# A change to a kernel

A Trainium2 kernel in raw Bass. Each change is traced through the code before it is run; then its result is given, and at the end why.

## The inputs

From the reference program:

~~~python
D_MODEL = 1024
BATCH = 1
SEQ = 1024
DEPTH = 1
GLA_HEADS = 4
GLA_DK = 64
GLA_DV = 128
GLA_GATE_RANK = 16
GLA_GATE_TAU = 16.0
GLA_CHUNK = 64
DIFF_HEADS = 4
DIFF_DK = 64
DIFF_DV = 2 * DIFF_DK
ROPE_DIM = DIFF_DK // 4
ROPE_THETA = 500000.0
Q_BLOCK = 128
MIX_WIDTH = GLA_HEADS * GLA_DV + DIFF_HEADS * DIFF_DV
IN_SPLITS = [
    GLA_HEADS * GLA_DK,
    GLA_HEADS * GLA_DK,
    GLA_HEADS * GLA_DV,
    GLA_GATE_RANK,
    GLA_HEADS * GLA_DV,
    2 * DIFF_HEADS * DIFF_DK,
    2 * DIFF_HEADS * DIFF_DK,
    DIFF_HEADS * DIFF_DV,
]
IN_WIDTH = int(sum(IN_SPLITS))
SPLIT_IDX = [int(v) for v in np.cumsum(IN_SPLITS)[:-1]]
PEER_HEADS = 8
PEER_NKEYS = 128
PEER_EXPERTS = PEER_NKEYS * PEER_NKEYS
PEER_QDIM = 256
PEER_TOPK = 16
PEER_TOKEN_BLOCK = 128
RMS_EPS = 1e-6
kernel_name = "hymba_gla_diffattn_peer_block"
_drawn_inputs = setup_inputs
def setup_inputs(seed: int = 0) -> dict:
    key = jax.random.key(seed)
    ks = jax.random.split(key, 24)
    f32 = jnp.float32
    L, D = DEPTH, D_MODEL
    nrm = lambda k, shape, sc: jax.random.normal(k, shape, f32) * sc
    x = jax.random.normal(ks[0], (BATCH, SEQ, D), f32)
    offsets = jax.random.randint(ks[1], (BATCH, 1), 0, 4096, dtype=jnp.int32)
    positions = (jnp.arange(SEQ, dtype=jnp.int32)[None, :] + offsets).astype(jnp.int32)
    return {
        "x": x,
        "positions": positions,
        "g_mix": 1.0 + nrm(ks[2], (L, D), 0.1),
        "w_in": nrm(ks[3], (L, D, IN_WIDTH), D ** -0.5),
        "w_gla_gate": nrm(ks[4], (L, GLA_GATE_RANK, GLA_HEADS * GLA_DK), GLA_GATE_RANK ** -0.5),
        "b_gla_gate": nrm(ks[5], (L, GLA_HEADS * GLA_DK), 0.1),
        "g_gla_out": 1.0 + nrm(ks[6], (L, GLA_DV), 0.1),
        "g_q": 1.0 + nrm(ks[7], (L, DIFF_DK), 0.1),
        "g_k": 1.0 + nrm(ks[8], (L, DIFF_DK), 0.1),
        "lambda_q1": nrm(ks[9], (L, DIFF_DK), 0.1),
        "lambda_k1": nrm(ks[10], (L, DIFF_DK), 0.1),
        "lambda_q2": nrm(ks[11], (L, DIFF_DK), 0.1),
        "lambda_k2": nrm(ks[12], (L, DIFF_DK), 0.1),
        "g_diff_sub": 1.0 + nrm(ks[13], (L, DIFF_DV), 0.1),
        "w_out": nrm(ks[14], (L, MIX_WIDTH, D), MIX_WIDTH ** -0.5),
        "g_ffn": 1.0 + nrm(ks[15], (L, D), 0.1),
        "w_peer_q": nrm(ks[16], (L, D, PEER_HEADS * PEER_QDIM), D ** -0.5),
        "peer_sub_keys": nrm(ks[17], (L, PEER_HEADS, 2, PEER_NKEYS, PEER_QDIM // 2), (PEER_QDIM // 2) ** -0.5),
        "peer_u": nrm(ks[18], (L, PEER_EXPERTS, D), D ** -0.5),
        "peer_v": nrm(ks[19], (L, PEER_EXPERTS, D), 0.5),
    }
def setup_inputs(seed=0):
    import zlib
    import numpy as np
    out = dict(_drawn_inputs(seed))
    spreads = {}
    factors = {'lambda_q1': 2.794, 'lambda_k1': 5.286}
    for name, (base, spread) in spreads.items():
        noise = np.random.default_rng([zlib.crc32(name.encode()), seed]).standard_normal(out[name].shape)
        drawn = base * np.exp(spread * noise) if base else spread * noise
        out[name] = __import__('jax').numpy.asarray(drawn.astype(out[name].dtype))
    for name, factor in factors.items():
        out[name] = (out[name] * factor).astype(out[name].dtype)
    return out
~~~

## The kernel

This version passes the check below. Parts that the changes do not touch are left out, as marked.

~~~python
import itertools
from contextlib import ExitStack
import numpy as np
import concourse.bass as bass
from concourse import mybir
F32 = mybir.dt.float32
F16 = mybir.dt.float16
BF16 = mybir.dt.bfloat16
I32 = mybir.dt.int32
U32 = mybir.dt.uint32
ALU = mybir.AluOpType
ACT = mybir.ActivationFunctionType
AX = mybir.AxisListType
P = 128
SEQ = 1024
D = 1024
KT = D // P
NT = SEQ // P
HALF = 512
GLA_H, GLA_DK, GLA_DV, GLA_RANK, GLA_TAU, CHUNK = 4, 64, 128, 16, 16.0, 64
# ... lines 21 to 26 left out
PEER_H, NKEYS, QDIM, TOPK = 8, 128, 256, 16
PICKS = PEER_H * TOPK
NS = 2
ND = NT - NS
DSEQ = ND * P
DHALF = DSEQ // 2
# ... lines 33 to 35 left out
BASE = 64
# ... lines 37 to 41 left out
    def step(self, ins):
        self.n += 1
        ins.then_inc(self.sem, 1)
# ... lines 45 to 49 left out
class Space:
# ... lines 51 to 54 left out
    def ps(self, name, shape, dt=F32):
        return self.ctx.enter_context(self.nc.psum_tensor(f"{self.tag}_{name}", shape, dt))
# ... lines 57 to 61 left out
class Constants:
    def __init__(self, nc, io, T, S):
        self.nc, self.io, self.T = nc, io, T
# ... lines 65 to 84 left out
        nc, io, T = self.nc, self.io, self.T
# ... lines 86 to 89 left out
        nc, io, T = self.nc, self.io, self.T
# ... lines 91 to 101 left out
        nc, T = self.nc, self.T
# ... lines 103 to 110 left out
        c.step(nc.gpsimd.affine_select(out=T.ident[:], in_=T.ident[:], compare_op=ALU.not_equal, fill=1.0,
                                       base=0, pattern=[[-1, P]], channel_multiplier=1))
        c.step(nc.gpsimd.affine_select(out=T.causal[:], in_=T.causal[:], compare_op=ALU.is_ge, fill=-1e30,
                                       base=0, pattern=[[-1, P]], channel_multiplier=1))
        c.step(nc.gpsimd.affine_select(out=T.tri[:], in_=T.tri[:], compare_op=ALU.is_ge, fill=0.0,
                                       base=0, pattern=[[1, P]], channel_multiplier=-1))
# ... lines 117 to 120 left out
        nc, T = self.nc, self.T
        dve.wait_ge(self.gain_loaded, 16)
        nc.vector.tensor_scalar(T.g_mix[:], T.g_mix[:], S_W, None, ALU.mult).then_inc(self.gain_ready, 1)
    def tables(self, dve):
        nc, T = self.nc, self.T
# ... lines 126 to 139 left out
        for part in (c1, c2, c3):
            c.link(nc.vector.scalar_tensor_tensor(flat, self.turns[:], -part, flat, ALU.mult, ALU.add))
# ... lines 142 to 152 left out
        nc, T = self.nc, self.T
# ... lines 154 to 158 left out
        nc, T = self.nc, self.T
# ... lines 160 to 163 left out
def split_mm(pe, out, a_hi, a_lo, b_hi, b_lo, first, last):
    pe.matmul(out, a_hi, b_hi, start=first, stop=False)
    pe.matmul(out, a_hi, b_lo, start=False, stop=False)
    return pe.matmul(out, a_lo, b_hi, start=False, stop=last)
COLS = [("qk", 0, 512), ("ga", 1024, GLA_RANK), ("gv", 512, 512), ("gr", 1040, 512), ("dq", 1552, 512),
        ("dk", 2064, 512), ("dv", 2576, 512)]
GA_T = SEQ // 4
# ... lines 171 to 181 left out
def project_in(nc, io, T):
    KVR = 4
    with ExitStack() as ctx:
        S = Space(nc, ctx, "a")
# ... lines 186 to 190 left out
        w_in = S.sb("w_in", [P, 2, 2, HALF])
        w_hi = S.sb("w_hi", [P, 2, KT, HALF], F16)
        w_lo = S.sb("w_lo", [P, 2, KT, HALF], F16)
        sq = S.sb("sq", [P, 2, HALF])
# ... lines 195 to 198 left out
        acc = [S.ps(f"acc{b}", [P, HALF]) for b in range(3)]
        spare = S.ps("spare", [P, HALF])
        turned = [S.ps(f"turned{b}", [P, KT, P]) for b in range(2)]
# ... lines 202 to 271 left out
        o_n = flat_cum[:, 0:2 * HALF].rearrange("p (b h v) -> p b h v", b=2, h=GLA_H)
        act_gla = gla_out(T)
        four = [gate[n // 2][:, n % 2 * HALF:(n % 2 + 1) * HALF] for n in range(4)]
# ... lines 275 to 330 left out
        def _(act):
# ... lines 332 to 389 left out
            for half in range(2):
                if half:
                    const.sines(act)
                for j in range(4):
                    r = 4 * half + j
                    act.wait_ge(acc_full, r + 1)
                    nc.scalar.activation(T.gqk[:, j, half * HALF:(half + 1) * HALF], acc[r % 3][:], ACT.Copy,
# ... lines 397 to 444 left out
        def _(dve):
# ... lines 446 to 459 left out
            def rope(x, c):
# ... lines 461 to 463 left out
                tmp = [x_in[:, 2 + n // 2, n % 2 * HALF:(n % 2 + 1) * HALF].rearrange(
# ... lines 465 to 520 left out
            def norms(t):
# ... lines 522 to 525 left out
                for h in range(GLA_H):
                    cols = slice(h * GLA_DV, (h + 1) * GLA_DV)
                    last = nc.vector.scalar_tensor_tensor(o_n[:, t % 2, h, :], o_s[:, t % 2, cols], oss[:, t, h:h + 1],
                                                          T.gr[:, t, cols], ALU.mult, ALU.mult)
# ... lines 530 to 537 left out
            for t in range(NT):
                dve.wait_ge(hi_done, t + 1)
                toks = slice(t * P, (t + 1) * P)
                nc.vector.scalar_tensor_tensor(T.act_lo[:, :, toks], turned[t % 2][:], S_ACT, T.act_hi[:, :, toks],
# ... lines 542 to 611 left out
        def _(pe):
# ... lines 613 to 640 left out
            def scores(t):
# ... lines 642 to 646 left out
                for h in range(GLA_H):
                    r = slice((h % 2) * GLA_DK, (h % 2 + 1) * GLA_DK)
                    toks = slice(t * P, (t + 1) * P)
                    last = pe.matmul(att[h % 2][:, h // 2, :], T.gqk[r, 2 + h // 2, toks], T.gqk[r, h // 2, toks],
                                     start=True, stop=True)
                last.then_inc(att_done, 1)
            def outputs(t):
                pe.wait_ge(masked, t + 1)
                if t:
                    pe.wait_ge(o_free, t)
                for h in range(GLA_H):
                    r = slice((h % 2) * GLA_DK, (h % 2 + 1) * GLA_DK)
                    last = pe.matmul(o[h % 2][:, h // 2, :], att_m[:, t % 2, h, :], T.gv[:, t, h * GLA_DV:(h + 1) * GLA_DV],
                                     start=True, stop=False)
                    for c in range(2):
                        toks = slice(t * P + c * CHUNK, t * P + (c + 1) * CHUNK)
                        last = pe.matmul(o[h % 2][c * CHUNK:(c + 1) * CHUNK, h // 2, :], T.gqk[r, h // 2, toks],
                                         state[r, 2 * t + c, h // 2, :], start=False, stop=True)
                last.then_inc(o_done, 1)
# ... lines 666 to 679 left out
            for half in range(2):
                if half:
                    pe.wait_ge(lo_done, NT)
                toks = slice(half * HALF, (half + 1) * HALF)
                for j in range(4):
# ... lines 685 to 687 left out
                    for k in range(KT):
                        last = split_mm(pe, acc[r % 3][:], w_hi[:, 0, k, j * P:(j + 1) * P],
                                        w_lo[:, 0, k, j * P:(j + 1) * P], T.act_hi[:, k, toks], T.act_lo[:, k, toks],
# ... lines 691 to 696 left out
            for r in range(4):
                n = first_result[1] + r
                pe.wait_ge(acc_free, BASE + n - 2)
                toks = slice(r * GA_T, (r + 1) * GA_T)
                for k in range(KT):
                    last = split_mm(pe, acc[n % 3][0:GLA_RANK, 0:GA_T], w_hi[:, 1, k, 0:GLA_RANK],
                                    w_lo[:, 1, k, 0:GLA_RANK], T.act_hi[:, k, toks], T.act_lo[:, k, toks],
                                    k == 0, k == KT - 1)
                last.then_inc(acc_full, 1)
            for c in range(2, len(COLS)):
                pe.wait_ge(w_lo_done, PIECES * (c + 1))
                for t in range(NT):
# ... lines 709 to 711 left out
                    toks = slice(t * P, (t + 1) * P)
                    for k in range(KT):
                        last = split_mm(pe, acc[n % 3][:], T.act_hi[:, k, toks], T.act_lo[:, k, toks],
# ... lines 715 to 724 left out
                    for n in tile_of(slot, OUTPUTS):
                        outputs(n)
                    for n in tile_of(slot, TURNS_O):
                        turn_output(n)
                if COLS[c][0] == "gv":
                    pe.wait_ge(acc_free, BASE + first_result[2])
                    for ct in range(2):
                        for half in range(2):
                            toks = slice(half * HALF, (half + 1) * HALF)
                            last = pe.matmul(gate[ct][:, toks], T.w_gate[:, ct * P:(ct + 1) * P], ga[:, toks],
# ... lines 735 to 739 left out
def tile_at(step, first):
    b, off = divmod(step - first, DIFF_H)
# ... lines 742 to 754 left out
def diff_attention(nc, io, T):
    SCALE = DIFF_DK ** -0.5
    with ExitStack() as ctx:
        S = Space(nc, ctx, "d")
# ... lines 759 to 771 left out
        ring = [S.ps(f"ring{b}", [P, SEQ]) for b in range(3)]
        a_ps = S.ps("a_ps", [P, HALF])
        o = S.ps("o", [P, DIFF_DV])
# ... lines 775 to 777 left out
        def qk_of(b, n):
            return ring[buffers["qk", b][0]][:, n * HALF:(n + 1) * HALF].rearrange("p (h t) -> p h t", h=DIFF_H)
        def turned_of(b):
            return ring[buffers["turn", b][0]][:, 0:HALF].rearrange("p (h t) -> p h t", h=DIFF_H)
# ... lines 782 to 828 left out
        def _(pe):
            pe.wait_ge(mask_ready, 2)
            def take(*what):
# ... lines 832 to 834 left out
                elif had and had[0] == "qk":
                    pe.wait_ge(qk_lo, 2 * had[1] + 2)
                elif had:
# ... lines 838 to 844 left out
            def scores(u, m):
# ... lines 846 to 852 left out
                for k0 in range(0, keys, HALF):
                    k1 = min(keys, k0 + HALF)
                    toks = slice(b * P, (b + 1) * P)
                    split_mm(pe, sc[:, k0:k1], q_hi[r, h, toks], q_lo[r, h, toks], k_hi[r, h, k0:k1],
# ... lines 857 to 948 left out
        def _(dve):
            c = Chain(dve, vec_step)
            def qk_low(b):
                toks = slice(b * P, (b + 1) * P)
                for n, (hi, lo) in enumerate(((q_hi, q_lo), (k_hi, k_lo))):
                    dve.wait_ge(qk_hi, 2 * b + n + 1)
                    nc.vector.scalar_tensor_tensor(lo[:, :, toks], qk_of(b, n), S_ACT, hi[:, :, toks], ALU.mult,
# ... lines 956 to 985 left out
            def turned_lo(b):
                dve.wait_ge(hi_done, b + 1)
                toks = slice(b * P, (b + 1) * P)
                nc.vector.scalar_tensor_tensor(T.act_lo[:, DIFF_H:2 * DIFF_H, toks], turned_of(b), T.g_sub[:, 0:1],
                                               T.act_hi[:, DIFF_H:2 * DIFF_H, toks], ALU.mult,
# ... lines 991 to 1006 left out
def project_out(nc, io, T):
    with ExitStack() as ctx:
        S = Space(nc, ctx, "o")
# ... lines 1010 to 1013 left out
        def normed_tile(t):
            return T.xs[:, t, :] if t < NS else xs[:, t % 2, :]
# ... lines 1016 to 1018 left out
        acc = [S.ps(f"acc{b}", [P, D]) for b in range(2)]
        turned = [S.ps(f"turned{b}", [P, KT, P]) for b in range(2)]
# ... lines 1021 to 1054 left out
        def _(pe):
            def project(t):
                if t >= 2:
                    pe.wait_ge(h_done, t - 1)
                toks = slice(t * P, (t + 1) * P)
                for k in range(KT):
                    if t == 0:
                        pe.wait_ge(w_lo_done, k + 1)
                    for half in range(2):
                        cols = slice(half * HALF, (half + 1) * HALF)
                        last = split_mm(pe, acc[t % 2][:, cols], T.act_hi[:, k, toks], T.act_lo[:, k, toks],
                                        w_hi[:, k, cols], w_lo[:, k, cols], k == 0, k == KT - 1)
# ... lines 1067 to 1095 left out
        def _(dve):
# ... lines 1097 to 1101 left out
            for t in range(NT + 1):
# ... lines 1103 to 1112 left out
                if t:
                    dve.wait_ge(hi_done, t)
                    toks = slice((t - 1) * P, t * P)
                    nc.vector.scalar_tensor_tensor(T.act_lo[:, :, toks], turned[(t - 1) % 2][:], S_ACT,
                                                   T.act_hi[:, :, toks], ALU.mult, ALU.subtract).then_inc(lo_done, 1)
S_U = 64.0
EARLY_R = 2
EARLY_S = 4
EARLY_RING = 2
ROWS = 5
SPREAD_JOBS = 0
BLOCK = 64
NBLOCK = DSEQ // BLOCK
# ... lines 1126 to 1128 left out
N_RETRIEVE = sum(HEAD_TILES)
N_EARLY = N_RETRIEVE + EARLY_S * NBLOCK
class EarlyTiles:
    def __init__(self, nc, io, T, S, ring, first, count):
        self.nc, self.T, self.ring = nc, T, ring
        rows = io.peer_u[0, first * P:(first + count) * P, :]
        self.u_rows = rows.rearrange("(c b p) d -> c b p d", b=ring, p=P)
        self.kept_rows = T.kept[first * P:(first + count) * P, :].rearrange("(c b p) t -> c b p t", b=ring, p=P)
# ... lines 1137 to 1141 left out
        self.u_ps = S.ps("u_ps", [P, KT, P])
        self.hid = [S.ps(f"hid{b}", [P, HALF])[:, 0:DHALF] for b in range(2)]
# ... lines 1144 to 1147 left out
        self.u_lo_done = S.sem("u_lo_done")
        self.hid_done = S.sem("hid_done")
        self.gelu_done = S.sem("gelu_done")
# ... lines 1151 to 1153 left out
    def prime_scalar(self, act):
        act.sem_inc(self.u_all_done, BASE)
        act.sem_inc(self.gelu_done, BASE)
        for b in range(self.ring):
            act.sem_inc(self.kept[b], BASE)
    def prime_gpsimd(self, pool):
        pool.sem_inc(self.u_lo_done, BASE)
    def load(self, sp, c, b, again=True):
# ... lines 1162 to 1164 left out
    def keep(self, queue, c, b):
        queue.wait_ge(self.gelu_done, BASE + 2 * (c * self.ring + b) + 2)
# ... lines 1167 to 1170 left out
    def turn(self, pe, c, b):
        pe.wait_ge(self.u_loaded[b], c * 16 + 16)
        pe.wait_ge(self.u_all_done, BASE + c * self.ring + b)
        for k in range(KT):
            last = pe.transpose(self.u_ps[:, k, :], self.u_in[b][:, k * P:(k + 1) * P], self.T.ident[:])
        last.then_inc(self.u_turned, 1)
    def split(self, act, c, b):
# ... lines 1178 to 1180 left out
        self.nc.scalar.activation(self.u_hi[b][:], self.u_ps[:], ACT.Copy, scale=S_U).then_inc(self.u_hi_done, 1)
        act.wait_ge(self.u_lo_done, BASE + n)
        self.nc.scalar.activation(self.u_all[:], self.u_ps[:], ACT.Copy, scale=S_U).then_inc(self.u_all_done, 1)
    def low(self, pool, c, b):
# ... lines 1185 to 1187 left out
        self.nc.gpsimd.tensor_tensor(self.u_lo[b][:], self.u_all[:], self.u_hi[b][:],
                                     ALU.subtract).then_inc(self.u_lo_done, 1)
    def hidden(self, pe, c, b, half):
        n = c * self.ring + b
        if half == 0:
            pe.wait_ge(self.u_lo_done, BASE + n + 1)
        pe.wait_ge(self.gelu_done, BASE + 2 * (n - 1) + half + 1)
        toks = slice(NS * P + half * DHALF, NS * P + (half + 1) * DHALF)
        for k in range(KT):
            last = split_mm(pe, self.hid[half], self.u_hi[b][:, k, :], self.u_lo[b][:, k, :],
                            self.T.act_hi[:, k, toks], self.T.act_lo[:, k, toks], k == 0, k == KT - 1)
        last.then_inc(self.hid_done, 1)
    def gelu(self, act, c, b, half):
# ... lines 1201 to 1204 left out
        self.nc.scalar.activation(self.gel[b][:, half * DHALF:(half + 1) * DHALF], self.hid[half], ACT.Gelu,
                                  scale=1.0 / (S_U * S_ACT)).then_inc(self.gelu_done, 1)
# ... lines 1207 to 1210 left out
def retrieve(nc, io, T):
    with ExitStack() as ctx:
        S = Space(nc, ctx, "r")
# ... lines 1214 to 1229 left out
        part = S.sb("part", [P, 2, NT * TOPK], U32)
# ... lines 1231 to 1240 left out
        bank = [S.ps(f"bank{r}", [P, 4, NKEYS]) for r in range(4)]
# ... lines 1242 to 1286 left out
        def _(pe):
            E.prime_tensor(pe)
            def queries(h, slot, first=False, sets=(0, 1)):
                pe.wait_ge(w_lo_done, h + 1)
                for m, half in ((m, half) for m in sets for half in range(2)):
                    r = 2 * m + half
                    if first:
# ... lines 1294 to 1296 left out
                    toks, cols = slice(half * HALF, (half + 1) * HALF), slice(m * P, (m + 1) * P)
                    for k in range(KT):
                        last = split_mm(pe, bank[r][:].rearrange("p a b -> p (a b)"), w_hi[slot][:, k, cols],
                                        w_lo[slot][:, k, cols], T.act_hi[:, k, toks], T.act_lo[:, k, toks],
# ... lines 1301 to 1315 left out
            for m in range(2):
                queries(0, 0, first=True, sets=(m,))
# ... lines 1318 to 1331 left out
            for n in range(3):
                for g in range(2):
# ... lines 1334 to 1336 left out
                    for j in range(ND // 2):
                        last = pe.transpose(bank[r % 4][:, j, :], picked[n][:, NS + ND // 2 * g + j, :], T.ident[:])
                    last.then_inc(all_turned, 1)
        @block.scalar
        def _(act):
# ... lines 1342 to 1347 left out
            def queries_out(h, sets=(0, 1)):
                for m, half in ((m, half) for m in sets for half in range(2)):
                    r = 2 * m + half
                    act.wait_ge(q_done, 4 * h + r + 1)
                    nc.scalar.activation(q_t[:, m, half * HALF:(half + 1) * HALF],
                                         bank[r][:].rearrange("p a b -> p (a b)"), ACT.Copy,
                                         scale=UNSCALE).then_inc(q_out, 1)
            def scores_out(h, first=False, sets=(0, 1)):
                if not first:
# ... lines 1357 to 1370 left out
            for m in range(2):
                queries_out(0, sets=(m,))
                scores_out(0, first=True, sets=(m,))
# ... lines 1374 to 1390 left out
            for r in range(6):
                act.wait_ge(all_turned, r + 1)
                n, g = r // 2, r % 2
                nc.scalar.activation(T.picked_t[n][:, g * DHALF:(g + 1) * DHALF], bank[r % 4][:, 0:ND // 2].rearrange(
# ... lines 1395 to 1426 left out
        def _(dve):
# ... lines 1428 to 1432 left out
            def top16(c, groups):
# ... lines 1434 to 1438 left out
                for step in range(4):
                    for g, rows in enumerate(groups):
# ... lines 1441 to 1443 left out
                        for v, w, o, i in rows:
                            if step == 0:
                                c.step(nc.vector.max(o[:, 0:8], v))
                            elif step == 1:
                                c.step(nc.vector.max_index(i[:, 0:8], o[:, 0:8], v))
                                c.step(nc.vector.match_replace(w, o[:, 0:8], v, FLOOR))
                            elif step == 2:
# ... lines 1451 to 1471 left out
            for h in range(PEER_H):
# ... lines 1473 to 1496 left out
                c.step(nc.vector.tensor_scalar(part[:, 0, :], pos[:], 3, None, ALU.logical_shift_right))
                c.step(nc.vector.tensor_scalar(part[:, 1, :], pos[:], 2, None, ALU.logical_shift_right))
                c.step(nc.vector.tensor_copy(pos_f[:], pos[:]))
                c.wait()
                c.step(nc.vector.tensor_scalar(row[0][:], part[:, 0, :], -1.0, 0.0, ALU.add, ALU.max))
# ... lines 1502 to 1505 left out
                c.link(nc.vector.scalar_tensor_tensor(row[1][:], part[:, 1, :], -6.0, row[0][:], ALU.add, ALU.max))
# ... lines 1507 to 1523 left out
            nc.vector.scalar_tensor_tensor(T.row_index[:], picked[0][:, 0:NS, :], float(NKEYS), picked[1][:, 0:NS, :],
                                           ALU.mult, ALU.add)
            nc.vector.tensor_copy(T.row_weight[:], picked[2][:, 0:NS, :])
BANK_T = 4
S_G = 1024.0
def spread_weights(nc, io, T):
    RING = 4
    STEPS = BLOCK // BANK_T
    with ExitStack() as ctx:
        S = Space(nc, ctx, "e")
# ... lines 1534 to 1542 left out
        tab = [S.ps(f"tab{r}", [P, BANK_T, P]) for r in range(RING)]
# ... lines 1544 to 1549 left out
        F = T.first
# ... lines 1551 to 1561 left out
        def _(dve):
# ... lines 1563 to 1574 left out
            for n in range(ALL):
                s, r = n % STEPS, n % RING
                toks = slice(n * BANK_T, (n + 1) * BANK_T)
                def each(x):
                    return lanes(x[:, toks], 1, P, P, BANK_T)
                nc.vector.tensor_tensor(same[s % 2][:], iota[:], each(key2), ALU.is_equal).then_inc(same_done, 1)
                dve.wait_ge(spread, BASE - RING + 1 + n)
                nc.vector.tensor_tensor(right[r][:], lanes(T.iota[:], 1, P, BANK_T, P),
                                        lanes(key1_t[:, toks], 2, P, BANK_T, P), ALU.is_equal)
# ... lines 1584 to 1586 left out
                for q in range(SPREAD_JOBS * n // ALL, SPREAD_JOBS * (n + 1) // ALL):
                    row_job(q)
            for b in range(2):
                dve.wait_ge(next_hi, b + 1)
                nc.vector.scalar_tensor_tensor(F.u_lo[b][:], E.u_ps[:], S_U, F.u_hi[b][:], ALU.mult,
                                               ALU.subtract).then_inc(next_lo, 1)
        @block.tensor
        def _(pe):
            E.prime_tensor(pe)
            pe.sem_inc(spread, BASE)
            def step(blk, last):
                for s in range(STEPS):
                    n, r = blk * STEPS + s, s % RING
                    pe.wait_ge(built, n + 1)
                    pe.wait_ge(out, BASE - RING + 1 + n)
                    for j in range(BANK_T):
                        for part in range(2):
                            mm = pe.matmul(tab[r][:, j, :], left[r][:, part, :, j], right[r][:, j, :],
                                           start=part == 0, stop=part == 1)
                    mm.then_inc(spread, 1)
                    if s in HALVES:
                        b, half = HALVES[s]
                        if half == 0 and b + 1 < EARLY_S:
                            E.turn(pe, *ring_at(blk, b + 1))
                        elif half == 0 and not last:
                            E.turn(pe, *ring_at(blk + 1, 0))
                        E.hidden(pe, *ring_at(blk, b), half)
            E.turn(pe, 0, 0)
            with pe.Fori(0, NBLOCK - 1) as blk:
                step(blk, False)
            step(NBLOCK - 1, True)
            def turn(b):
                for k in range(KT):
                    last = pe.transpose(E.u_ps[:, k, :], F.u_in[b][:, k * P:(k + 1) * P], T.ident[:])
# ... lines 1621 to 1625 left out
            pe.wait_ge(E.gelu_done, BASE + 2 * EARLY_S * NBLOCK)
            for half in range(2):
                toks = slice(NS * P + half * DHALF, NS * P + (half + 1) * DHALF)
                for k in range(KT):
                    last = split_mm(pe, E.hid[half], F.u_hi[0][:, k, :], F.u_lo[0][:, k, :], T.act_hi[:, k, toks],
                                    T.act_lo[:, k, toks], k == 0, k == KT - 1)
                last.then_inc(next_hidden, 1)
        @block.scalar
        def _(act):
# ... lines 1635 to 1638 left out
            def step(blk, last):
                for s in range(STEPS):
                    n, r = blk * STEPS + s, s % RING
                    slot, at = s // (STEPS // 2), s % (STEPS // 2) * BANK_T
                    if at == 0:
                        act.wait_ge(stored[slot], BASE + blk * 16)
                    act.wait_ge(spread, BASE + 1 + n)
                    nc.scalar.activation(stage[slot][:, :, at:at + BANK_T],
                                         tab[r][:].rearrange("p t i -> p i t"), ACT.Copy).then_inc(out, 1)
                    if s in HALVES:
                        b, half = HALVES[s]
                        if half == 0 and b + 1 < EARLY_S:
                            E.split(act, *ring_at(blk, b + 1))
                        elif half == 0 and not last:
                            E.split(act, *ring_at(blk + 1, 0))
                        E.gelu(act, *ring_at(blk, b), half)
            E.split(act, 0, 0)
            with act.Fori(0, NBLOCK - 1) as blk:
                step(blk, False)
            step(NBLOCK - 1, True)
            for b in range(2):
                act.wait_ge(next_turned, b + 1)
                nc.scalar.activation(F.u_hi[b][:], E.u_ps[:], ACT.Copy, scale=S_U).then_inc(next_hi, 1)
            for half in range(2):
                act.wait_ge(next_hidden, half + 1)
                nc.scalar.activation(F.gel[0][:, half * DHALF:(half + 1) * DHALF], E.hid[half], ACT.Gelu,
                                     scale=1.0 / (S_U * S_ACT))
        @block.gpsimd
        def _(pool):
# ... lines 1668 to 1677 left out
            for n in range(BLOCKS_TILES):
                E.low(pool, *ring_at(n // EARLY_S, n % EARLY_S))
                upto = SPREAD_JOBS * (n + 1) // BLOCKS_TILES + ROWS if SPREAD_JOBS or n + 1 == BLOCKS_TILES else 0
# ... lines 1681 to 1683 left out
            for b in range(ROWS):
                pool.wait_ge(row_loaded[b], 16 * (SPREAD_JOBS // ROWS + 1))
        @block.sync
        def _(sp):
            def step(blk, last):
                for b in range(EARLY_S):
                    if b + EARLY_RING + 1 < EARLY_S or not last:
                        E.load(sp, *ring_at(blk, b + EARLY_RING + 1))
                    E.keep(sp, *ring_at(blk, b))
                    if b % (EARLY_S // 2) == EARLY_S // 2 - 1:
                        slot = b // (EARLY_S // 2)
                        sp.wait_ge(out, BASE + blk * STEPS + (slot + 1) * (STEPS // 2))
                        sp.dma_start(T.dense.rearrange("(c b) j r -> c b j r", b=2)[blk, slot],
                                     stage[slot][:].rearrange("p i t -> p (i t)")).then_inc(stored[slot], 16)
# ... lines 1698 to 1700 left out
            for b in range(2):
                rows = slice((N_EARLY + b) * P, (N_EARLY + b + 1) * P)
                sp.dma_start(F.u_in[b][:], io.peer_u[0, rows, :]).then_inc(next_loaded, 16)
            with sp.Fori(0, NBLOCK - 1) as blk:
                step(blk, False)
            step(NBLOCK - 1, True)
            for b in range(2):
                rows = slice((N_EARLY + 2 + b) * P, (N_EARLY + 3 + b) * P)
                sp.wait_ge(next_turned, b + 1)
                sp.dma_start(F.u_in[b][:], io.peer_u[0, rows, :]).then_inc(next_loaded, 16)
            for slot in range(2):
                sp.wait_ge(stored[slot], BASE + 16 * NBLOCK)
            sp.wait_ge(next_loaded, 64)
            E.all_kept(sp, EARLY_S * NBLOCK)
S_A = 64.0
GROUP = 4
NE = NKEYS
def experts(nc, io, T):
    LOOP = 2 * GROUP
    LATE = (NE - N_EARLY) // LOOP
    TURNS = NE // LOOP
    with ExitStack() as ctx:
        S = Space(nc, ctx, "f")
        v_in = [S.sb(f"v_in{b}", [P, D]) for b in range(2)]
        g_in = [S.sb(f"g_in{b}", [P, NTB, GROUP * TB]) for b in range(2)]
        u_in, u_hi, u_lo, gel = T.first.u_in, T.first.u_hi, T.first.u_lo, T.first.gel
        a_hi = [[S.sb(f"a_hi{g}{j}", [P, DSEQ], F16) for j in range(GROUP)] for g in range(2)]
        a_lo = [[S.sb(f"a_lo{g}{j}", [P, DSEQ], F16) for j in range(GROUP)] for g in range(2)]
        v_hi = [[S.sb(f"v_hi{g}{j}", [P, D], F16) for j in range(GROUP)] for g in range(2)]
        v_lo = [[S.sb(f"v_lo{g}{j}", [P, D], F16) for j in range(GROUP)] for g in range(2)]
# ... lines 1731 to 1737 stand in the diff
        u_loaded = [S.sem(f"u_loaded{b}") for b in range(2)]
        gel_loaded = [S.sem(f"gel_loaded{b}") for b in range(2)]
        u_turned = S.sem("u_turned")
        u_hi_done = S.sem("u_hi_done")
        u_lo_done = S.sem("u_lo_done")
        hid_done = S.sem("hid_done")
        gelu_done = S.sem("gelu_done")
        stored = S.sem("stored")
        y_done = S.sem("y_done")
        v_hi_done = S.sem("v_hi_done")
        a_hi_done = S.sem("a_hi_done")
        a_done = S.sem("a_done")
        a_lo_done = S.sem("a_lo_done")
        y_added = S.sem("y_added")
        v_lo_done = S.sem("v_lo_done")
        row_loaded = [S.sem(f"row_loaded{b}") for b in range(ROWS)]
        row_used = S.sem("row_used")
        row_gelu = S.sem("row_gelu")
        row_a_done = S.sem("row_a_done")
        block = ctx.enter_context(nc.Block())
# ... lines 1758 to 1770 stand in the diff
        def _(sp):
            u_v = io.peer_u[0, N_EARLY * P:NE * P, :].rearrange("(c m p) d -> c m p d", m=LOOP, p=P)
            kept_v = T.kept.rearrange("(c m p) t -> c m p t", m=LOOP, p=P)
            out_v = io.out[0].rearrange("(t p) d -> p t d", p=P)
            def step(c, view, early=False, first=False):
                at, count = (0, N_EARLY) if early else (N_EARLY, NE - N_EARLY)
                v_v = io.peer_v[0, at * P:(at + count) * P, :].rearrange("(c m p) d -> c m p d", m=LOOP, p=P)
                g_v = T.dense[:, :, at * TB:(at + count) * TB].rearrange("b j (c g r) -> c g j b r", g=2,
                                                                              r=GROUP * TB)
                def load_g(g, n):
                    sp.wait_ge(a_done, BASE + n - GROUP)
                    sp.dma_start(g_in[g][:], g_v[view, g]).then_inc(g_loaded[g], 16)
                def load_u(n, m):
                    sp.wait_ge(u_turned, BASE + n - 1)
                    sp.dma_start(u_in[m % 2][:], u_v[view, m]).then_inc(u_loaded[m % 2], 16)
                for m in range(LOOP):
                    n = c * LOOP + m
                    if m % GROUP == 0:
                        load_g(m // GROUP, n)
                    if early:
                        sp.wait_ge(a_lo_done, BASE + n - 1)
                        sp.dma_start(gel[m % 2][:], kept_v[view, m]).then_inc(gel_loaded[m % 2], 16)
                    elif first and 2 <= m < LOOP - 2:
                        load_u(n + 2, m + 2)
                    elif not first:
                        load_u(n, m)
                    sp.wait_ge(v_lo_done, BASE + n - 1)
                    sp.dma_start(v_in[m % 2][:], v_v[view, m]).then_inc(v_loaded[m % 2], 16)
            for b in range(2):
                sp.sem_inc(u_loaded[b], 32)
            step(0, 0, first=True)
            with sp.Fori(1, LATE) as c:
                step(c, c)
            with sp.Fori(0, TURNS - LATE) as e:
                step(e + LATE, e, early=True)
            for t in range(NT):
# ... lines 1807 to 1813 stand in the diff
        def _(pe):
            pe.sem_inc(u_turned, BASE + 2)
            pe.sem_inc(hid_done, BASE + 1)
            pe.sem_inc(y_done, BASE)
            def turn(n, m):
                pe.wait_ge(u_loaded[m % 2], n * 8 + (16 - 8 * (m % 2)))
                pe.wait_ge(u_lo_done, BASE + n)
                for k in range(KT):
                    last = pe.transpose(u_ps[:, k, :], u_in[m % 2][:, k * P:(k + 1) * P], T.ident[:])
                last.then_inc(u_turned, 1)
            def hidden(n, m, between=None):
                pe.wait_ge(u_lo_done, BASE + n + 1)
                pe.wait_ge(gelu_done, BASE + n - 1)
                for half in range(2):
                    if half and between is not None:
                        turn(between, between)
                    toks = slice(NS * P + half * DHALF, NS * P + (half + 1) * DHALF)
                    for k in range(KT):
# ... lines 1832 to 1857 stand in the diff
            with pe.Fori(1, LATE - 1) as c:
                for m in range(LOOP):
# ... lines 1860 to 1870 stand in the diff
            act.sem_inc(u_hi_done, BASE + 2)
            act.sem_inc(v_hi_done, BASE)
            act.sem_inc(a_hi_done, BASE)
            def hi_u(n, m):
                act.wait_ge(u_turned, BASE + n + 1)
                act.wait_ge(hid_done, BASE + n - 1)
                nc.scalar.activation(u_hi[m % 2][:], u_ps[:], ACT.Copy, scale=S_U).then_inc(u_hi_done, 1)
            def hi_v(n):
                m = n % LOOP
                act.wait_ge(v_loaded[m % 2], 16 * (n // 2 + 1))
                nc.scalar.activation(v_hi[m // GROUP][m % GROUP][:], v_in[m % 2][:], ACT.Copy).then_inc(v_hi_done, 1)
            def gelu(n):
                m = n % LOOP
                act.wait_ge(hid_done, BASE + n + 1)
                act.wait_ge(a_lo_done, BASE + n - 1)
                nc.scalar.activation(gel[m % 2][:].rearrange("p (a t) -> p a t", a=2), hid[m % 2], ACT.Gelu,
                                     scale=1.0 / (S_U * S_ACT)).then_inc(gelu_done, 1)
            def hi_a(n):
                m = n % LOOP
                act.wait_ge(a_done, BASE + n + 1)
                nc.scalar.activation(a_hi[m // GROUP][m % GROUP][:], gel[m % 2][:], ACT.Copy).then_inc(a_hi_done, 1)
            def step(n):
                m = n % LOOP
                g, j = m // GROUP, m % GROUP
                early = n >= EARLY_FROM
                if 2 < n < EARLY_FROM - 1:
                    hi_u(n + 1, m + 1)
                if j == 0 and n >= LOOP:
                    act.wait_ge(y_done, BASE + YB * (n // GROUP - 1))
                if n > 2:
                    hi_v(n)
                if not early:
                    gelu(n)
                hi_a(n)
# ... lines 1905 to 1912 left out
            for n in range(2, NE):
                for i in range(NS):
                    if jobs_before(n - 1) < PICKS * (i + 1) <= jobs_before(n):
                        act.wait_ge(row_used, PICKS * (i + 1) - SPREAD_JOBS)
# ... lines 1917 to 1919 left out
        def _(pool):
            pool.sem_inc(v_lo_done, BASE)
            def fetch(q):
                table = io.peer_u[0] if q < UROWS else io.peer_v[0]
                tile, pick = place(q)
                pool.wait_ge(row_used, q - SPREAD_JOBS - ROWS + 1)
                nc.gpsimd.indirect_dma_start(
                    out=rows[q % ROWS][:], out_offset=None, in_=table,
                    in_offset=bass.IndirectOffsetOnAxis(ap=T.row_index[:, tile, pick:pick + 1], axis=0)).then_inc(
                        row_loaded[q % ROWS], 16)
            for n in range(NE):
                m = n % LOOP
                g, j = m // GROUP, m % GROUP
                pool.wait_ge(v_hi_done, BASE + n + 1)
                nc.gpsimd.tensor_tensor(v_lo[g][j][:], v_in[m % 2][:], v_hi[g][j][:],
                                        ALU.subtract).then_inc(v_lo_done, 1)
                for q in range(jobs_before(n) + ROWS, min(JOBS, jobs_before(n + 1) + ROWS)):
                    fetch(q)
        @block.vector
        def _(dve):
            dve.sem_inc(u_lo_done, BASE + 2)
            dve.sem_inc(a_done, BASE)
            dve.sem_inc(a_lo_done, BASE)
            dve.sem_inc(y_added, BASE)
            def lo_u(n, m):
                dve.wait_ge(u_hi_done, BASE + n + 1)
                nc.vector.scalar_tensor_tensor(u_lo[m % 2][:], u_ps[:], S_U, u_hi[m % 2][:], ALU.mult,
                                               ALU.subtract).then_inc(u_lo_done, 1)
# ... lines 1948 to 1956 stand in the diff
                row = rows[q % ROWS][:]
                if q >= SPREAD_JOBS + ROWS:
                    dve.wait_ge(row_loaded[q % ROWS], 16 * ((q - SPREAD_JOBS) // ROWS))
                if q < UROWS:
                    nc.vector.scalar_tensor_tensor(row, row, 1.0, T.xs[:, tile, :], ALU.mult, ALU.mult,
                                                   accum_out=row_hid[:, tile, pick:pick + 1]).then_inc(row_used, 1)
                    return
                if pick == 0:
                    dve.wait_ge(row_gelu, tile + 1)
                    nc.vector.tensor_tensor(row_a[:, tile, :], row_hid[:, tile, :], T.row_weight[:, tile, :],
                                            ALU.mult).then_inc(row_a_done, 1)
                    dve.wait_ge(row_a_done, tile + 1)
                else:
                    dve.wait_ge(row_used, q - SPREAD_JOBS)
                nc.vector.scalar_tensor_tensor(T.h[:, tile, :], row, row_a[:, tile, pick:pick + 1], T.h[:, tile, :],
                                               ALU.mult, ALU.add).then_inc(row_used, 1)
            def step(n):
                m = n % LOOP
                g, j = m // GROUP, m % GROUP
                early = n >= EARLY_FROM
                jobs = iter(range(jobs_before(n), jobs_before(n + 1)))
                def row_jobs(count):
                    for q in itertools.islice(jobs, count):
                        row_job(q)
                if 2 < n < EARLY_FROM - 1:
                    lo_u(n + 1, m + 1)
                if not early:
                    row_jobs(4)
                if j == 0:
                    dve.wait_ge(g_loaded[g], n // LOOP * 16 + 16)
                if early:
                    dve.wait_ge(gel_loaded[m % 2], 16 * ((n - EARLY_FROM) // 2 + 1))
                else:
                    dve.wait_ge(gelu_done, BASE + n + 1)
                b = gel[m % 2][:].rearrange("p (b t) -> p b t", t=TB)
                nc.vector.scalar_tensor_tensor(
                    b, b, S_A / S_G, g_in[g][:].rearrange("p b (i t) -> p b i t", t=TB)[:, :, j, :], ALU.mult,
                    ALU.mult).then_inc(a_done, 1)
                y_too = n >= GROUP
                if y_too:
                    add_y(n // GROUP - 1, j * YS)
                row_jobs(1)
                dve.wait_ge(a_hi_done, BASE + n + 1)
                nc.vector.tensor_tensor(a_lo[g][j][:], gel[m % 2][:], a_hi[g][j][:], ALU.subtract).then_inc(a_lo_done, 1)
                for k in range(j * YS + 1, (j + 1) * YS):
                    if y_too:
                        add_y(n // GROUP - 1, k)
                    row_jobs(1)
                row_jobs(2)
            lo_u(2, 2)
            lo_u(3, 3)
            for n in range(NE):
                step(n)
            for k in range(YB):
                add_y(NE // GROUP - 1, k)
def allocate_constants(S):
    T = Names()
    T.ident = S.sb("ident", [P, P])
    T.iota = S.sb("iota", [P, P])
    T.mhalf = S.sb("mhalf", [P, 8])
    T.eps = S.sb("eps", [P, 8])
    T.g_mix = S.sb("g_mix", [P, KT])
    T.g_sub = S.sb("g_sub", [P, 1])
    T.b_gate = S.sb("b_gate", [P, 2])
    T.neg_lam = S.sb("neg_lam", [P, 1])
    T.act_hi = S.sb("act_hi", [P, KT, SEQ], F16)
    T.act_lo = S.sb("act_lo", [P, KT, SEQ], F16)
    return T
def allocate_diff(S, T):
    T.causal = S.sb("causal", [P, P])
    T.tri = S.sb("tri", [P, P])
    T.iota_i = S.sb("iota_i", [P, P], I32)
    T.g_gla = S.sb("g_gla", [P, GLA_DV])
    T.g_q = S.sb("g_q", [P, DIFF_DK])
    T.g_k = S.sb("g_k", [P, DIFF_DK])
    T.w_gate = S.sb("w_gate", [GLA_RANK, GLA_H * GLA_DK])
    T.sin = S.sb("sin", [P, NT, HROPE])
    T.cos = S.sb("cos", [P, NT, HROPE])
    T.dq = S.sb("dq", [P, NT, HALF])
    T.dk = S.sb("dk", [P, NT, HALF])
    T.dv = S.sb("dv", [P, NT, HALF])
def allocate_gla(S, T):
    T.gqk = S.sb("gqk", [P, 4, SEQ])
    T.cum = S.sb("cum", [P, 2, SEQ])
    T.gv = S.sb("gv", [P, NT, HALF])
# ... lines 2042 to 2044 left out
def allocate_gr(S, T):
    T.gr = S.sb("gr", [P, NT, HALF], side="right")[:]
    flat = T.gr.rearrange("p t n -> p (t n)")
    T.w_peer = flat[:, 0:KT * QDIM].rearrange("p (k c) -> p k c", k=KT)
    T.keys = flat[:, KT * QDIM:].rearrange("p (n k) -> p n k", n=NSET)
# ... lines 2050 to 2057 left out
def hybrid_block(nc, io):
    dense = nc.dram_tensor("dense_weights", [NTB, NKEYS, NKEYS * TB], F32, kind="Internal").ap()
    kept = nc.dram_tensor("early_tiles", [N_EARLY * NKEYS, DSEQ], F32, kind="Internal").ap()
    with ExitStack() as whole, ExitStack() as peer, ExitStack() as out:
        T = allocate_constants(Space(nc, whole, "p"))
        T.dense, T.kept = dense, kept
# ... lines 2064 to 2071 left out
        S = Space(nc, whole, "p")
        T.h = S.sb("h", [P, NT, D])
        T.xs = S.sb("xs", [P, NS, D])
        T.row_index = S.sb("row_index", [P, NS, PICKS], U32)
        T.row_weight = S.sb("row_weight", [P, NS, PICKS])
        T.row_hid = S.sb("row_hid", [P, NS, PICKS])
        stage(nc, project_out, io, T)
        out.close()
        with ExitStack() as picks:
# ... lines 2081 to 2085 left out
            T.first = allocate_first(Space(nc, whole, "x"))
# ... lines 2087 to 2107 left out
~~~

## The check

Each version is built for the chip and then run in the instruction-level simulator with its race detector on. The run must end, and the outputs must be finite and agree with the reference within bounds. A version can fail by a data race, a semaphore race, a deadlock, NaN or inf, wrong values, a read of memory that it has not written, or a refusal by the build. The simulator fills memory that was never written with NaN and refuses most reads of bytes that still belong to an earlier tile.

## Change 1, to the kernel above

~~~diff
--- before.py
+++ after.py
@@ -1731,7 +1731,8 @@
         rows, row_hid = T.first.rows, T.row_hid
         row_a = S.sb("row_a", [P, NS, PICKS])
         u_ps = S.ps("u_ps", [P, KT, P])
-        hid = [S.ps(f"hid{b}", [P, 2, HALF])[:, :, 0:DHALF] for b in range(2)]
+        hid_banks = [S.ps(f"hid{b}", [P, 2, HALF]) for b in range(2)]
+        hid = [banks[:, :, 0:DHALF] for banks in hid_banks]
         y = [S.ps(f"y{b}", [P, HALF]) for b in range(2)]
         v_loaded = [S.sem(f"v_loaded{b}") for b in range(2)]
         g_loaded = [S.sem(f"g_loaded{b}") for b in range(2)]
@@ -1758,13 +1759,23 @@
         YB = ND * (D // HALF)
         YS = YB // GROUP
         y_place = [(k // 2, k % 2) for k in range(YB)]
+        RESIDENT = LATE * LOOP // GROUP - 1
+        LAST = NE // GROUP - 1
+        resident = [u_ps[:].rearrange("p k c -> p (k c)")[:, h * HALF:(h + 1) * HALF] for h in range(2)] + [
+            hid_banks[b][:, h, :] for b in range(2) for h in range(2)]
+        def y_bank(k, stay):
+            if not stay:
+                return y[k % 2][:]
+            return resident[k // 2] if k % 2 else y[k // 2 % 2][:]
+        def added(group_n, k):
+            return YB * RESIDENT + YB // 2 * (group_n - RESIDENT) + (k + 1) // 2
         UROWS = NS * PICKS
         JOBS = 2 * UROWS
         EARLY_FROM = LATE * LOOP
-        LATE_JOBS = JOBS - SPREAD_JOBS - 2 * N_EARLY
+        LATE_JOBS = JOBS - SPREAD_JOBS - 5 * N_EARLY // 2
         def jobs_before(n):
             late, early = min(n, EARLY_FROM), max(n - EARLY_FROM, 0)
-            return min(JOBS, SPREAD_JOBS + LATE_JOBS * max(late - GROUP, 0) // (EARLY_FROM - GROUP) + 2 * early)
+            return min(JOBS, SPREAD_JOBS + LATE_JOBS * max(late - GROUP, 0) // (EARLY_FROM - GROUP) + 5 * early // 2)
         def place(q):
             return q % UROWS // PICKS, q % PICKS
         @block.sync
@@ -1807,7 +1818,7 @@
                 if t < NS:
                     sp.wait_ge(row_used, UROWS - SPREAD_JOBS + PICKS * (t + 1))
                 else:
-                    sp.wait_ge(y_added, BASE + YB * (NE // GROUP - 1) + 2 * (t - NS) + 2)
+                    sp.wait_ge(y_added, BASE + added(LAST, 0) + 2 * (t - NS) + 2)
                 sp.dma_start(out_v[:, t, :], T.h[:, t, :]).then_inc(stored, 16)
             sp.wait_ge(stored, 16 * NT)
         @block.tensor
@@ -1832,26 +1843,34 @@
                         last = split_mm(pe, hid[m % 2][:, half, :], u_hi[m % 2][:, k, :], u_lo[m % 2][:, k, :],
                                         T.act_hi[:, k, toks], T.act_lo[:, k, toks], k == 0, k == KT - 1)
                 last.then_inc(hid_done, 1)
-            def outputs(group_n, g, part):
+            def outputs(group_n, g, part, stay=False, start=True, stop=False):
                 if part == 0:
                     pe.wait_ge(a_lo_done, BASE + GROUP * (group_n + 1))
                     pe.wait_ge(v_lo_done, BASE + GROUP * (group_n + 1))
                 for k in range(part * YS, (part + 1) * YS):
                     t, half = y_place[k]
-                    pe.wait_ge(y_added, BASE + YB * group_n + k - 1)
+                    held = stay and k % 2 == 1
+                    if not stay:
+                        pe.wait_ge(y_added, BASE + YB * group_n + k - 1)
+                    elif not held:
+                        pe.wait_ge(y_added, BASE + added(group_n, k) - 1)
+                    elif start and k == 1:
+                        pe.wait_ge(gelu_done, BASE + EARLY_FROM)
+                        pe.wait_ge(u_lo_done, BASE + EARLY_FROM)
                     for j in range(GROUP):
                         toks, cols = slice(t * P, (t + 1) * P), slice(half * HALF, (half + 1) * HALF)
-                        last = split_mm(pe, y[k % 2][:], a_hi[g][j][:, toks], a_lo[g][j][:, toks],
-                                        v_hi[g][j][:, cols], v_lo[g][j][:, cols], j == 0, j == GROUP - 1)
+                        last = split_mm(pe, y_bank(k, stay), a_hi[g][j][:, toks], a_lo[g][j][:, toks],
+                                        v_hi[g][j][:, cols], v_lo[g][j][:, cols], j == 0 and (start or not held),
+                                        j == GROUP - 1 and (stop or not held))
                     last.then_inc(y_done, 1)
-            def step(c, m, y_too=True, u_too=True, early=False):
+            def step(c, m, y_too=True, u_too=True, early=False, first=False):
                 n = c * LOOP + m
                 if u_too and not early:
                     turn(n + 1, m + 1)
                 if not early:
                     hidden(n, m)
                 if y_too:
-                    outputs(2 * c + m // GROUP - 1, (m // GROUP + 1) % 2, m % GROUP)
+                    outputs(2 * c + m // GROUP - 1, (m // GROUP + 1) % 2, m % GROUP, stay=early, start=first or not early)
             hidden(1, 1, between=2)
             for m in range(2, LOOP):
                 step(0, m, y_too=m >= GROUP)
@@ -1860,11 +1879,13 @@
                     step(c, m)
             for m in range(LOOP):
                 step(LATE - 1, m, u_too=m < LOOP - 1)
-            with pe.Fori(LATE, TURNS) as c:
+            for m in range(LOOP):
+                step(LATE, m, early=True, first=m < GROUP)
+            with pe.Fori(LATE + 1, TURNS) as c:
                 for m in range(LOOP):
                     step(c, m, early=True)
             for part in range(GROUP):
-                outputs(NE // GROUP - 1, 1, part)
+                outputs(LAST, 1, part, stay=True, start=False, stop=True)
         @block.scalar
         def _(act):
             act.sem_inc(gelu_done, BASE + 1)
@@ -1948,9 +1969,15 @@
             def add_y(group_n, k):
                 t, half = y_place[k]
                 cols = slice(half * HALF, (half + 1) * HALF)
+                stay = group_n >= RESIDENT
+                if stay and k % 2 and group_n < LAST:
+                    return
                 dve.wait_ge(y_done, BASE + YB * group_n + k + 1)
-                dve.wait_ge(y_added, BASE + YB * (group_n - 1) + k + 1)
-                nc.vector.scalar_tensor_tensor(T.h[:, NS + t, cols], y[k % 2][:], 1.0 / S_A, T.h[:, NS + t, cols],
+                if group_n <= RESIDENT or k % 2:
+                    dve.wait_ge(y_added, BASE + YB * (min(group_n, RESIDENT) - 1) + k + 1)
+                else:
+                    dve.wait_ge(y_added, BASE + added(group_n - 1, k) + 1)
+                nc.vector.scalar_tensor_tensor(T.h[:, NS + t, cols], y_bank(k, stay), 1.0 / S_A, T.h[:, NS + t, cols],
                                                ALU.mult, ALU.add).then_inc(y_added, 1)
             def row_job(q):
                 tile, pick = place(q)
~~~

### Trace

1. Hunks in order.
 - PSUM: `hid_banks` keeps both full `[P, 2, HALF]` tensors; `hid` becomes views of them.
 - Helpers: `RESIDENT`, `LAST`, `resident` (six banks from `u_ps` and `hid_banks`), `y_bank`, `added`; the early job rate goes from 2 to 5/2 per step.
 - Sync: the output store's `y_added` threshold.
 - Tensor `outputs`: `stay`, `start`, `stop`, new waits on `y_added`, `gelu_done`, `u_lo_done`, new bank choice and accumulation flags.
 - Tensor loops: turn LATE is peeled, the Fori starts at LATE + 1, and the tail call gets `stay=True, start=False, stop=True`.
 - Vector `add_y`: skips odd k in stay groups before LAST; new waits and bank.

2. Constants. ND = 6, so YB = 12 and YS = 3. LOOP = 8, TURNS = 16, NE = 128, LAST = 31. HEAD_TILES is not printed, so LATE stays symbolic. With R = RESIDENT = 2·LATE − 1, the first early step (c = LATE, m = 0) computes `2 * c + m // GROUP - 1` = R, so `stay=early` in `outputs` and `group_n >= RESIDENT` in `add_y` name the same groups.

3. Banks. `u_ps` is 8·128·4 = 4096 bytes per partition, two banks; `hid_banks` are two banks each; `y` is two more: 8 in all, as before. Odd k = 1, 3, …, 11 map to `resident[0..5]`, one 512-column bank each. Even k use `y[k // 2 % 2]`: 0, 4, 8 use y[0], and 2, 6, 10 use y[1]. No two held sums share a bank, so one `start` cannot clear another's written bits.

4. Do held sums start once and then add? In turn LATE, `first=m < GROUP` gives start=True for group R only, all four parts, so each odd k gets `first_mm` at j = 0 once. Groups R+1 to 31 pass start=False, and `j == 0 and (start or not held)` is False for held k. The PSUM page of the Trainium skill says a matmul without `first_mm` adds where the bit is set, and no other matmul touches these banks once early work begins. The sums persist correctly; `stop` comes at group 31.

5. Are `u_ps` and `hid` free at the first held write? `gelu_done` is primed with BASE + 1 and gelu(n) runs for n = 1 to EARLY_FROM − 1, presumably from left-out lines for the first few n: BASE + EARLY_FROM in total. `u_lo_done` is primed with BASE + 2, then lo_u(2), lo_u(3) and lo_u(4..EARLY_FROM − 1) give BASE + EARLY_FROM. The waits at k = 1 demand exactly these totals, and lo_u itself follows hi_u through `u_hi_done`. Later held banks follow on the same tensor queue.

6. Even-k waits in group R. Before it, `y_added` is BASE + 12R. k = 0 waits for 12R − 1: the old user of y[0] is k = 10 of group R−1, its 11th add, covered. k = 2 waits for 12R, covering k = 11. k = 4 waits for 12R + 1 (add of 0), and k = 6 for 12R + 2 (adds of 0 and 2). All right.

7. Middle group, R < g < 31: six adds each, in order 0, 2, 4, 6, 8, 10. With B = 12R + 6(g − R), k = 0 waits for B − 1, the fifth add of the previous group (k = 8, y[0]). k = 2 waits for B (k = 10). k = 6 waits for B + 2, the adds of 0 and 2. Every threshold covers the last reader of that bank.

8. Last group, g = 31, let B = added(31, 0). Here the skip `group_n < LAST` is false, so the vector engine adds every k: 0, 1, 2, 3, and so on, each incrementing `y_added`. After k = 2 is added the count is B + 3. Does `added(group_n, k) - 1` still name the right add? It computes B + k/2 − 1.
 - k = 4: waits for B + 1, which is add 0, the last reader of y[0]. Covered.
 - k = 6: waits for B + 2, met by adds 0 and 1. Bank y[1] holds k = 2, whose read is the third add, B + 3. Not covered.
 - k = 8: waits for B + 3 (adds 0, 1, 2); y[0] holds k = 4, read at B + 5. Not covered.
 - k = 10: waits for B + 4; y[1] holds k = 6, read at B + 7. Not covered.

9. Does another line order k = 6 after the read of k = 2? Held k = 3 and k = 5 carry no wait, since `start` is False. The part-0 waits on `a_lo_done` and `v_lo_done` concern the operands, already at BASE + 128. `y_done` runs from the tensor engine to the vector engine and only makes the read follow the k = 2 write. The vector wait `added(group_n - 1, k) + 1` concerns `T.h` from group 30. Nothing makes the k = 6 matmul with `first_mm` on y[1] wait for the vector read of k = 2.

10. How likely is the overlap in time? Between k = 2 and k = 6 the tensor engine issues three results of 12 matmuls, so the vector engine would normally have read y[1] already. The values could therefore come out right; the ordering is still missing, and a detector that follows semaphore thresholds reports it. A detector judging only actual overlap could miss it.

11. Remaining vector waits: odd k in group 31 waits for BASE + 12(R − 1) + k + 1, the last add to that `T.h` half, in group R − 1. Group R even k uses the same form. Group R+1 even k waits for added(R, k) + 1, the matching add. Their reads are sound.

12. Operand reuse. In step n at j = 0, `add_y(n // GROUP - 1, 0)` is even and never skipped; its `y_done` wait proves group n//4 − 2 finished before `a_lo` is overwritten. `y_done` still rises 12 per group, so the scalar wait for `a_hi` and `v_hi` holds.

13. Output store: for t it wants B + 2(t − 2) + 2; group 31 adds both halves of each tile in order, so the count is exact.

14. Jobs: 5·N_EARLY//2 is subtracted and added back, so `jobs_before(NE)` = 512. An early step has at most 3 jobs against slots 1 + 2 + 2 = 5, so none is dropped. Row jobs touch tiles 0 and 1 of `T.h`, apart from NS + t. No wait cycle appears: every threshold is reached.

15. Weighing: resident accumulation, bank handover and counts hold until the tail. There `added` counts six adds per group while group 31 makes twelve, leaving y[1] at k = 6, then y[0] at k = 8 and y[1] at k = 10, rewritten without an ordering against the vector reads. The forecast is a data race on PSUM; the remaining doubt is whether the detector credits the favourable timing.

Verdict before the run: it fails with a data race (chance of passing: 22 in 100).

### Result

The version failed with a data race.

~~~text
PsumBankConflict: PSUM bank conflict (core 0): PE WRITE(f_y1) and the earlier DVE READ(f_y1) both use PSUM bank 7, partitions 0-31, and nothing orders them: the earlier instruction is DVE instruction #3650 and engine PE is only synchronized with DVE instructions through #3649.
Prior Instruction I-22610 : DVE TensorScalarPtr wait:S[f_y_added]>=324 out=[dt.float32@p_h_set+3072:[[8192, 128], [1, 512]]] in=[dt.float32@f_y1_set:[[512, 128], [1, 512]], 0.015625, dt.float32@p_h_set+3072:[[8192, 128], [1, 512]]] op0=AluOpType.mult reverse0=False op1=AluOpType.add reverse1=False apply_transpose=False is_tensor_scalar_addr=False is_scalar_tensor_tensor=True is_tensor_tensor_scan=False negate_second_output=False  update:S[f_y_added]++1
Current Instruction I-16633 :  PE Matmult wait:S[f_y_added]>=330 out=[dt.float32@f_y1_set:[[512, 128], [1, 512]]] in=[dt.float16@f_v_hi10_set:[[1024, 128], [1, 512]], dt.float16@f_a_hi10_set+384:[[768, 128], [1, 128]]] start_tensor_calc=True stop_tensor_calc=False tile_size=(128, 128) tile_position=(0, 0) 
~~~

## Trying a fix

Step 8 found it: the PE wait at 330 is k = 6 of group 31, BASE + B + 2 with B = 264; DVE #3650, waiting at 324, is k = 2's read of `f_y1`. The last group must count k − 3 adds from k = 6 on.

~~~diff
--- before.py
+++ after.py
@@ -1854,5 +1854,5 @@
                         pe.wait_ge(y_added, BASE + YB * group_n + k - 1)
                     elif not held:
-                        pe.wait_ge(y_added, BASE + added(group_n, k) - 1)
+                        pe.wait_ge(y_added, BASE + added(group_n, 0) + max(k // 2 - 1, k - 3 if stop else -1))
                     elif start and k == 1:
                         pe.wait_ge(gelu_done, BASE + EARLY_FROM)
~~~

In the tail, k = 0, 2, 4, 6, 8, 10 now wait for B − 1, B, B + 1, B + 3, B + 5, B + 7, each the last read of that bank. Other groups keep their thresholds. Every awaited add needs only results issued earlier on the tensor queue, so no deadlock arises. The run had already reached the last group; the remaining risk is a fault in the last odd sums, the stores or the final values. Chance of passing: 90 in 100.

The patched version passed the check.

The run passed in the simulator, and the patched version was not run on a chip. The patch cures the fault: at k = 6, 8 and 10 of group 31 it supplies the missing order, and no threshold exceeds the bank's last read. Held sums and early rates stay. The thresholds at k = 8 and 10 were not tested alone.

## Why change 1 failed

Before the change every result of every group had its own add, so `YB * group_n + k - 1` always counted the last read of `y[k % 2]`. The tail gives each result an add again, but by then `added` counts even k alone.

The rule is in the PSUM page of the Trainium skill: a TensorE write and a VectorE read of one bank and quadrant at once collide, and hardware does not arbitrate. If the two overlapped on a chip, it would raise `PSUM_COLLISION` and the read could return wrong data; whether timing brings that about is not run.

The trace in hindsight. The forecast was right. Step 8 decided it: "k = 6: waits for B + 2, met by adds 0 and 1", while the read of k = 2 is B + 3; step 9 closed the other orderings.

Step 10's doubt is settled: the checker objects to missing order even with three results of 12 matmuls between. Step 2 left LATE symbolic because HEAD_TILES is not printed; B = 264 gives RESIDENT 13 and so LATE 7. Step 5 took the first `gelu` calls as "presumably" in left-out lines.

To carry over. When a group of results is drained at a different rate from the earlier ones, recount each semaphore threshold for that group, and check that each rewrite of a PSUM bank is ordered after the last read of what it overwrites, by its own wait or by one that already holds earlier on the same queue.
